# A change to a kernel

A Trainium2 kernel in Tile for eight cores. Each change is traced through the code before it is run; then its result is given, and at the end why.

## The inputs

From the reference program:

~~~python
D_MODEL = 1024
BATCH = 1
SEQ = 1024
DEPTH = 2
A_HEAD_DIM = 64
A_WIDTH = D_MODEL // 2
A_HEADS = A_WIDTH // A_HEAD_DIM
A_DECAY_LORA = 32
A_ICLR_LORA = 32
A_COLS = 4 * A_WIDTH + A_DECAY_LORA + A_ICLR_LORA
A_GN_EPS = 64e-5
B_HEAD_DIM = 64
B_WIDTH = D_MODEL // 2
B_HEADS = B_WIDTH // B_HEAD_DIM
B_KV_HEADS = 2
B_GROUP = B_HEADS // B_KV_HEADS
B_KV_WIDTH = B_KV_HEADS * B_HEAD_DIM
B_COLS = 2 * B_WIDTH + 2 * B_KV_WIDTH
WINDOW = 128
BLOCK = 128
REL_BUCKETS = 32
REL_MAX_DIST = 128
C_KEY_DIM = 128
C_VAL_DIM = 128
C_HEADS = D_MODEL // C_KEY_DIM
C_WIDTH = C_HEADS * C_VAL_DIM
C_COLS = 4 * C_WIDTH
CHUNK = 64
NORM_EPS = 1e-6
NEG_INF = -1e30
kernel_name = 'hybrid_rwkv7_swa_hgrn2_trunk'
_drawn_inputs = setup_float32
def setup_float32(seed: int = 0) -> dict:
    key = jax.random.key(0)
    ks = jax.random.split(key, 23)
    def nrm(k, shape, scale):
        return jax.random.normal(k, shape, jnp.float32) * scale
    def gain(k, n):
        return 1.0 + nrm(k, (n,), 0.05)
    return {
        'x': nrm(ks[0], (BATCH, SEQ, D_MODEL), 1.0),
        'rel_bias_table': nrm(ks[1], (REL_BUCKETS, B_HEADS), 0.5),
        'lower_bounds': nrm(ks[2], (DEPTH, C_HEADS * C_KEY_DIM), 0.1),
        'l0_pre_norm': gain(ks[3], D_MODEL),
        'l0_post_norm': gain(ks[4], D_MODEL),
        'l0_w_in': nrm(ks[5], (D_MODEL, A_COLS + B_COLS), D_MODEL ** -0.5),
        'l0_w_out': nrm(ks[6], (A_WIDTH + B_WIDTH, D_MODEL), (A_WIDTH + B_WIDTH) ** -0.5),
        'a_mu': jax.random.uniform(ks[7], (A_COLS,), jnp.float32),
        'a_w0': jax.random.uniform(ks[8], (A_WIDTH,), jnp.float32, minval=-6.0, maxval=1.0),
        'a_w2': nrm(ks[9], (A_DECAY_LORA, A_WIDTH), 0.1),
        'a_a0': nrm(ks[10], (A_WIDTH,), 0.5),
        'a_a2': nrm(ks[11], (A_ICLR_LORA, A_WIDTH), A_ICLR_LORA ** -0.5),
        'a_k_k': 0.85 + nrm(ks[12], (A_WIDTH,), 0.05),
        'a_k_a': gain(ks[13], A_WIDTH),
        'a_r_k': nrm(ks[14], (A_HEADS, A_HEAD_DIM), 0.1),
        'a_ln_w': gain(ks[15], A_WIDTH),
        'a_ln_b': nrm(ks[16], (A_WIDTH,), 0.01),
        'b_sinks': nrm(ks[17], (B_HEADS,), 1.0),
        'l1_pre_norm': gain(ks[18], D_MODEL),
        'l1_post_norm': gain(ks[19], D_MODEL),
        'l1_w_in': nrm(ks[20], (D_MODEL, C_COLS), D_MODEL ** -0.5),
        'l1_w_out': nrm(ks[21], (C_WIDTH, D_MODEL), C_WIDTH ** -0.5),
        'c_norm_w': gain(ks[22], C_VAL_DIM),
    }
def setup_float32(seed=0):
    import zlib
    import numpy as np
    out = dict(_drawn_inputs(seed))
    spreads = {}
    factors = {'lower_bounds': 7.187, 'a_ln_b': 6.51, 'b_sinks': 8.0}
    for name, (base, spread) in spreads.items():
        noise = np.random.default_rng([zlib.crc32(name.encode()), seed]).standard_normal(out[name].shape)
        drawn = base * np.exp(spread * noise) if base else spread * noise
        out[name] = __import__('jax').numpy.asarray(drawn.astype(out[name].dtype))
    for name, factor in factors.items():
        out[name] = (out[name] * factor).astype(out[name].dtype)
    return out
def setup_inputs():
    return {k: jnp.asarray(v).astype(jnp.bfloat16) for k, v in setup_float32(0).items()}
~~~

## The kernel

This version passes the check below. Parts that the changes do not touch are left out, as marked.

~~~python
import math
import numpy as np
import ml_dtypes
import concourse.bass as bass
import concourse.tile as tile
from concourse import mybir
BF = mybir.dt.bfloat16
F32 = mybir.dt.float32
ALU = mybir.AluOpType
AF = mybir.ActivationFunctionType
AX = mybir.AxisListType.X
ET = mybir.EngineType
ALLC = ("core_a", "core_b", "hbm")
GROUPS = [list(range(8))]
LSET = "natural_log_exp_and_others"
SSET = "silu_and_others"
NEG = -1e30
def input_shard_spec():
    v = (ALLC,)
    return {
        "x": (None, ALLC, None),
        "rel_bias_table": (None, ALLC),
# ... lines 23 to 33 left out
    }
def _bucket(d):
    big = 16 + (np.log(np.maximum(d, 1).astype(np.float32) / np.float32(16))
                / np.float32(math.log(8.0)) * np.float32(16)).astype(np.int32)
    return np.where(d < 16, d, np.minimum(big, 31))
def _consts():
    p = np.arange(128)
    f = np.arange(128)
# ... lines 42 to 74 left out
def kernel(tc, ins, outs):
    nc = tc.nc
    V, S, P, T = nc.vector, nc.scalar, nc.gpsimd, nc.tensor
    out = outs[0]
    cfull, coff, conehot = _consts()
    cdram = nc.inline_tensor(cfull, name="cmats")
    odram = nc.inline_tensor(conehot, name="conehot")
    e2dram = nc.dram_tensor("e2scratch", [512], BF)
    from contextlib import ExitStack
    with ExitStack() as es:
        cp = es.enter_context(tc.sbuf_pool(name="cp", bufs=1))
        psp = es.enter_context(tc.psum_pool(name="psp", bufs=5))
        psa = es.enter_context(tc.psum_pool(name="psa", bufs=3))
        hp = es.enter_context(tc.sbuf_pool(name="hp", bufs=1))
        _n = [0]
        def ps(shape, dt=F32):
            _n[0] += 1
            return psp.tile(shape, dt, tag="bank", name=f"ps{_n[0]}")
        def pa(shape, dt=F32):
            _n[0] += 1
            return psa.tile(shape, dt, tag="abank", name=f"pa{_n[0]}")
        cur = [cp]
        def sb(shape, dt=BF, name=None, tag=None):
            _n[0] += 1
            kw = {"tag": tag} if tag else {}
            return cur[0].tile(shape, dt, name=(name or "t") + str(_n[0]), **kw)
        def order(first, then):
            tc.add_manual_dep(then.ins, first.ins.name,
                              mybir.DependencyInfo(mybir.DependencyClass.NoSync, mybir.DependencyReason.DATA),
                              reason="table order")
        layer0 = es.enter_context(ExitStack())
        xs = sb([128, 1024], BF, "xs")
        nc.sync.dma_start(out=xs[:], in_=ins["x"][0])
        cm = sb([128, cfull.shape[1]], BF, "cm")
        nc.scalar.dma_start(out=cm[:, 0:128], in_=cdram[:, 0:128])
        S.preload_act_table_set(LSET)
        def C(k):
            o, n = coff[k]
            return cm[:, o:o + n]
        rowsA = sb([16, 128], BF, "rowsA")
        nc.scalar.dma_start(out=rowsA[0:8, :], in_=ins["l0_pre_norm"][:].rearrange("(k p) -> k p", p=128))
        nc.scalar.dma_start(out=rowsA[8:16, :], in_=ins["l1_pre_norm"][:].rearrange("(k p) -> k p", p=128))
        spid = nc.sync.partition_id()
        mu = ins["a_mu"]
        w0v = ins["l0_w_in"][:, :].rearrange("(k p) c -> p k c", p=128)
        W0 = sb([128, 8, 9, 64], BF, "W0")
        kvh = nc.sync.snap(spid >> 2)
        offs = [None, spid * 64 + 512, spid * 64, spid * 64 + 1024, spid * 64 + 1600,
                spid * 64 + 2112, kvh * 64 + 2624, kvh * 64 + 2752, spid * 64 + 2880]
        LORA, GK, GR, GV, GG, GQ, GKB, GVB, GGB = range(9)
        def loadw(g):
            o = offs[g]
            s = w0v[:, :, 1536:1600] if o is None else w0v[:, :, bass.ds(o, 64)]
            nc.sync.dma_start(out=W0[:, :, g, :], in_=s)
        rows = sb([16, 2, 64], BF, "rows")
        loadw(LORA)
        loadw(GK)
        nc.sync.dma_start(out=rows[0:3], in_=mu[0:1536].rearrange("(r c) -> r c", r=3)[:, bass.ds(spid * 64, 64)]
                          .unsqueeze(1).to_broadcast([3, 2, 64]))
        nc.sync.dma_start(out=rows[4:5], in_=mu[bass.ds(spid * 64 + 1600, 64)].unsqueeze(0).unsqueeze(0)
                          .to_broadcast([1, 2, 64]))
        loadw(GR)
        loadw(GV)
        def dup(ap):
            return ap.unsqueeze(0).unsqueeze(0).to_broadcast([1, 2, 64])
        nc.scalar.dma_start(out=rows[3:4], in_=dup(mu[1536:1600]))
        for r, nme in ((5, "a_w0"), (6, "a_a0"), (7, "a_k_k"), (8, "a_k_a"), (10, "a_ln_w"), (11, "a_ln_b")):
            nc.scalar.dma_start(out=rows[r:r + 1], in_=dup(ins[nme][:]))
        nc.scalar.dma_start(out=rows[9:10], in_=dup(ins["a_r_k"][:, :].flatten()))
        nc.scalar.dma_start(out=rows[12:13].rearrange("r a b -> r (a b)"), in_=ins["c_norm_w"][:].unsqueeze(0))
        nc.scalar.dma_start(out=rows[13:15].rearrange("r a b -> r (a b)"), in_=ins["lower_bounds"][:, :])
        nc.scalar.dma_start(out=rows[15:16].rearrange("r a b -> r (a b)"), in_=ins["c_norm_w"][:].unsqueeze(0))
        lw = sb([128, 2, 64], BF, "lw")
        P.memset(lw[:], 0.0)
        for h in range(2):
            nc.scalar.dma_start(out=lw[h * 64:h * 64 + 32, 0, :], in_=ins["a_w2"][:, :])
            nc.scalar.dma_start(out=lw[h * 64 + 32:h * 64 + 64, 1, :], in_=ins["a_a2"][:, :])
        oh = sb([33, 384], BF, "oh")
        nc.sync.dma_start(out=oh[:], in_=odram[:, :])
        tabc = sb([33, 1], BF, "tabc")
        P.memset(tabc[32:33, :], NEG)
        nc.sync.dma_start(out=tabc[0:32, :], in_=ins["rel_bias_table"][:, :])
        sink = sb([128, 1], BF, "sink")
        nc.sync.dma_start(out=sink[:], in_=ins["b_sinks"][:].partition_broadcast(128))
        nc.sync.dma_start(out=cm[:, 128:], in_=cdram[:, 128:])
        for g in (GG, GGB, GQ, GKB, GVB):
            loadw(g)
        kc = sb([128, 4], F32, "kc")
        for i, vv in enumerate((1e-6, 64e-5)):
            V.memset(kc[:, i:i + 1], vv)
        EPS, GEPS = kc[:, 0:1], kc[:, 1:2]
# ... lines 166 to 168 left out
        zer = sb([128, 128], BF, "zer")
        P.memset(zer[:], 0.0)
        ident = C("ident")
        prA_ps = pa([128, 16], BF)
        T.transpose(out=prA_ps[:], in_=rowsA[:], identity=ident[0:16, 0:16])
        prA = sb([128, 16], F32, "prA")
        V.tensor_copy(prA[:], prA_ps[:])
        def rms_fin(ss, name):
            r = sb([128, 1], F32, name + "r")
            S.activation(r[:], ss, AF.Ln, scale=1.0 / 1024, bias=EPS)
            e = S.activation(r[:], r[:], AF.Exp, scale=-0.5)
            return r, e
        def norm_T(src, r, pre0, name):
            hT = []
            for q in range(2):
                xn = sb([128, 512], BF, name + "n")
                V.tensor_scalar(xn[:], src[:, q * 512:q * 512 + 512], r[:], None, op0=ALU.mult)
                tp = ps([128, 4, 128], BF)
                for k in range(4):
                    T.transpose(out=tp[:, k, :], in_=xn[:, k * 128:k * 128 + 128], identity=ident)
                h = sb([128, 4, 128], BF, name + "T")
                if q == 0:
                    V.tensor_tensor(h[:], tp[:], prA[:, pre0:pre0 + 4].unsqueeze(2).to_broadcast([128, 4, 128]),
                                    op=ALU.mult)
                else:
                    for k in range(4):
                        S.activation(h[:, k], tp[:, k], AF.Copy, scale=prA[:, pre0 + 4 + k:pre0 + 5 + k])
                hT.append(h)
            return hT
        def allgather2(src, name):
            dst = [hp.tile([128, 8, 512], BF, name=f"{name}{q}", tag=f"H{q}") for q in range(2)]
            with tc.collective(replica_groups=GROUPS, shared_outs=[d[:] for d in dst], sems=2) as cc:
                incs = [cc.remote_dma_broadcast_einops(dst[q][:], src[q][:].rearrange("p k t -> p (k t)"),
                                                       remote_sem=cc.sems[q], repeat="R p f -> S p R f")
                        for q in range(2)]
                for q in range(2):
                    cc.wait_inc(cc.sems[q], incs[q], acquire=[dst[q][:]])
            v = [d[:].rearrange("p s (k t) -> p s k t", k=4) for d in dst]
            return dst, lambda k, s: v[k // 4][:, s, k % 4, :]
        def alltoall(src, name):
            dst = sb([128, 8, 128], BF, name)
            with tc.collective(replica_groups=GROUPS, shared_outs=[dst[:]], sems=1) as cc:
                (recv,) = cc.sems
                inc = cc.remote_dma_broadcast_einops(dst[:], src.rearrange("p (s f) -> p s f", s=8),
                                                     remote_sem=recv, rearrange="R p S f -> S p R f")
                cc.wait_inc(recv, inc, acquire=[dst[:]])
            return dst
        def warm(src, n):
            p = pa([128, 512])
            for i in range(n):
                T.matmul(p[:], lhsT=ident, rhs=src, start=(i == 0), stop=(i == n - 1))
            return p
        cur[0] = layer0.enter_context(tc.sbuf_pool(name="l0p", bufs=1))
        junk = sb([128, 1024], BF, "junk")
        ssx = sb([128, 1], F32, "ssx")
        S.activation(junk[:], xs[:], AF.Square, accum_out=ssx[:])
        rx, rxe = rms_fin(ssx[:], "x")
        hT0 = norm_T(xs[:], rx, 0, "h0")
        pre = S.preload_act_table_set("exp_and_others")
        order(rxe, pre)
        Hd, H0 = allgather2(hT0, "H0")
        wps = warm(hT0[0][:].rearrange("p k t -> p (k t)"), 16)
        pr_ps = pa([128, 16], BF)
        T.transpose(out=pr_ps[:], in_=rows[:].rearrange("r a b -> r (a b)"), identity=ident[0:16, 0:16])
        prm = cp.tile([128, 16], F32, name="prm")
        V.tensor_copy(prm[:], pr_ps[:])
        def prc(i):
            return prm[:, i:i + 1]
        omu = sb([128, 8], F32, "omu")
        V.tensor_scalar(omu[:, 0:5], prm[:, 0:5], -1.0, 1.0, op0=ALU.mult, op1=ALU.add)
        hb = sb([128, 8], F32, "hb")
        V.tensor_scalar(hb[:, 0:2], prm[:, 5:7], 0.5, None, op0=ALU.mult)
        V.tensor_scalar(hb[:, 2:3], prc(8), 0.5, None, op0=ALU.mult)
        V.tensor_scalar(hb[:, 3:4], prc(8), -0.5, 1.0, op0=ALU.mult, op1=ALU.add)
        V.tensor_scalar(hb[:, 4:7], prm[:, 9:12], 0.5, None, op0=ALU.mult)
        nsk = sb([128, 1], F32, "nsk")
        V.tensor_scalar(nsk[:], sink[:], -1.0, None, op0=ALU.mult)
        e2p = pa([1, 384])
        T.matmul(e2p[:, 0:384], lhsT=tabc[:], rhs=oh[:], start=True, stop=True)
        e2s = sb([1, 384], BF, "e2s")
# ... lines 249 to 256 left out
        wout0 = cp.tile([128, 8, 1024], BF, name="wout0")
        wp0 = cp.tile([128, 1024], BF, name="wp0")
        W1 = cp.tile([128, 8, 4, 128], BF, name="W1")
        wout1 = cp.tile([128, 8, 1024], BF, name="wout1")
        wp1 = cp.tile([128, 1024], BF, name="wp1")
# ... lines 262 to 267 left out
        nc.sync.dma_start(out=wp0[:], in_=ins["l0_post_norm"][:].partition_broadcast(128))
        w1v = ins["l1_w_in"][:, :].rearrange("(k p) c -> p k c", p=128)
        for g in (1, 0, 2, 3):
            nc.sync.dma_start(out=W1[:, :, g, :], in_=w1v[:, :, bass.ds(spid * 128 + g * 1024, 128)])
        nc.sync.dma_start(out=wout1[:], in_=ins["l1_w_out"][:, :].rearrange("(r p) c -> p r c", p=128))
        nc.sync.dma_start(out=wp1[:], in_=ins["l1_post_norm"][:].partition_broadcast(128))
        HS = [slice(0, 64), slice(64, 128)]
        Hall = [d[:].rearrange("p s (k t) -> p s k t", k=4) for d in Hd]
        def proj_part(p, g, kh):
            for k in range(kh * 4, kh * 4 + 4):
                for h in range(2):
                    T.matmul(p[HS[h], :], lhsT=W0[:, k, g, :], rhs=Hall[kh][:, 4 * h:4 * h + 4, k % 4, :],
                             start=(k == 0), stop=(k == 7))
        MU = {GR: 0, GK: 1, GV: 2, LORA: 3, GG: 4}
        def shifted(g, p):
            m = MU[g]
            sf = sb([128, 514], F32, f"sf{g}_", tag=f"sf{g % 2}")
            S.activation(sf[:, 1:513], p[:], AF.Copy, scale=prm[:, m:m + 1])
            P.memset(sf[0:64, 0:1], 0.0)
            P.tensor_copy(sf[64:128, 0:1], sf[0:64, 512:513])
            o = sb([128, 512], BF, f"f{g}_")
            V.scalar_tensor_tensor(o[:], p[:], omu[:, m:m + 1], sf[:, 0:512], op0=ALU.mult, op1=ALU.add)
            return o
        def j8(t):
            return t[:].rearrange("p (j t) -> p j t", j=8)
        crit = [LORA, GK, GR, GV]
        pcr = {g: ps([128, 512]) for g in crit}
        for kh in range(2):
            for g in crit:
                proj_part(pcr[g], g, kh)
        tanhs = []
        fl = shifted(LORA, pcr[LORA])
        lt = sb([128, 512], BF, "lt")
        tanhs.append(S.activation(lt[:], fl[:], AF.Tanh))
        zw = ps([128, 512])
        for h in range(2):
            T.matmul(zw[HS[h], :], lhsT=lw[HS[h], 0, :], rhs=lt[HS[h], :], start=True, stop=True)
        thw = sb([128, 512], F32, "thw")
        tanhs.append(S.activation(thw[:], zw[:], AF.Tanh, scale=0.5, bias=hb[:, 0:1]))
        za = ps([128, 512])
        for h in range(2):
# ... lines 309 to 351 left out
        AR = sb([128, 2, 8, 64], BF, "AR")
# ... lines 353 to 355 left out
        kh = sb([128, 8, 64], BF, "kh")
        SB_ = sb([128, 8, 2, 64], BF, "SB")
        SK_ = sb([128, 8, 2, 64], BF, "SK")
        LT = [sb([128, 8, 64], BF, "LT") for _ in range(6)]
        vt = sb([128, 8, 64], BF, "vt")
        RHS = sb([128, 8, 128], BF, "RHS")
        bht = sb([128, 8, 64], BF, "bht")
        kht = sb([128, 8, 64], BF, "kht")
        dD = sb([128, 8, 64], BF, "dD")
        i64 = C("id64")
        JS = [slice(0, 4), slice(4, 8)]
        def tr64(src3, pool=ps):
            tp = pool([128, 8, 64], BF)
            for j in range(8):
                for h in range(2):
                    T.transpose(out=tp[HS[h], j, :], in_=src3[HS[h], j, :], identity=ident[HS[h], HS[h]])
            return tp
        def lev(k):
            return C("lev")[:, k * 64:k * 64 + 64].unsqueeze(1).to_broadcast([128, 4, 64])
        def score(lh, q):
            p = ps([128, 4, 2, 64])
            for jj in range(4):
                j = q * 4 + jj
                for h in range(2):
                    T.matmul(p[HS[h], jj], lhsT=lh[HS[h], j, :], rhs=AR[HS[h], :, j, :], start=True, stop=True)
            return p
        Tm = [sb([128, 4, 64], BF, f"Tm{q}") for q in range(2)]
        TT = [sb([128, 4, 64], BF, f"TT{q}") for q in range(2)]
        for q in range(2):
# ... lines 385 to 390 left out
            NT = SB_[:, js, 0, :]
            V.tensor_tensor(LT[0][:, js], NT, lev(0), op=ALU.mult)
            V.tensor_tensor(TT[q][:], LT[0][:, js], i64.unsqueeze(1).to_broadcast([128, 4, 64]), op=ALU.add)
            for k in range(1, 6):
                (V if k < 2 else P).tensor_tensor(LT[k][:, js], NT, lev(k), op=ALU.mult)
        def with_ident(lhs, rhs, q, off):
            p = ps([128, 4, 64])
            for j in range(4):
                for h in range(2):
                    T.matmul(p[HS[h], j, :], lhsT=i64[HS[h], :], rhs=i64[HS[h], :], start=True, stop=False)
                    T.matmul(p[HS[h], j, :], lhsT=lhs[HS[h], off + j, :],
                             rhs=(rhs[HS[h], j, :] if rhs is not None else i64[HS[h], :]), start=False, stop=True)
            return p
        def plain(lhs, rhs):
            p = ps([128, 4, 64])
            for j in range(4):
                for h in range(2):
                    T.matmul(p[HS[h], j, :], lhsT=lhs[HS[h], j, :], rhs=rhs[HS[h], j, :], start=True, stop=True)
            return p
        def ev(q, dst, src):
            if q == 0:
                V.tensor_copy(dst, src)
            else:
                S.activation(dst, src, AF.Copy)
        for q in range(2):
            ev(q, Tm[q][:], with_ident(LT[0], None, q, q * 4)[:])
        for k in range(1, 6):
            X = [sb([128, 4, 64], BF, f"X{q}") for q in range(2)]
# ... lines 419 to 448 left out
        WU = sb([128, 8, 128], BF, "WU")
        GT = sb([128, 8, 64], BF, "GT")
        Hs = sb([128, 8, 128], F32, "Hs")
        P.memset(Hs[:, :, 0:64], 0.0)
        RT = sb([128, 8, 64], BF, "RT")
        for q in range(2):
            p = ps([128, 4, 128])
            for jj in range(4):
                for h in range(2):
                    T.matmul(p[HS[h], jj, :], lhsT=TT[q][HS[h], jj, :], rhs=RHS[HS[h], q * 4 + jj, :],
                             start=True, stop=True)
            ev(q, WU[:, JS[q]], p[:])
        for q in range(2):
            pG = ps([128, 4, 64])
            pH = ps([128, 4, 64])
            for jj in range(4):
                j = q * 4 + jj
                for h in range(2):
                    T.matmul(pG[HS[h], jj, :], lhsT=i64[HS[h], :], rhs=dD[HS[h], j, :], start=True, stop=False)
                    T.matmul(pG[HS[h], jj, :], lhsT=WU[HS[h], j, 0:64], rhs=bht[HS[h], j, :], start=False, stop=True)
                for h in range(2):
                    T.matmul(pH[HS[h], jj, :], lhsT=kht[HS[h], j, :], rhs=vt[HS[h], j, :], start=True, stop=False)
                    T.matmul(pH[HS[h], jj, :], lhsT=bht[HS[h], j, :], rhs=WU[HS[h], j, 64:128], start=False, stop=True)
            ev(q, GT[:, JS[q]], pG[:])
            ev(1 - q, Hs[:, JS[q], 64:128], pH[:])
        Ms = sb([128, 9, 128], BF, "Ms")
        P.memset(Ms[:, 0, 64:128], 0.0)
        P.memset(Ms[0:64, 0, 0:64], 0.0)
        P.tensor_copy(Ms[64:128, 0, 0:64], i64[64:128, :])
        for j in range(8):
            pm = ps([128, 128])
            for h in range(2):
                T.matmul(pm[HS[h], :], lhsT=GT[HS[h], j, :], rhs=Ms[HS[h], j, :], start=True, stop=True)
            V.tensor_tensor(Ms[:, j + 1, :], pm[:], Hs[:, j, :], op=ALU.add)
        pR = ps([128, 8, 64])
        for j in range(8):
# ... lines 485 to 509 left out
        YT = sb([128, 1024], BF, "YT")
# ... lines 511 to 514 left out
        GH = [slice(0, 256), slice(256, 512)]
# ... lines 516 to 525 left out
        for q in range(2):
            S.activation(gr[:, GH[q]], vps[q][:], AF.Ln, scale=1.0 / 64, bias=GEPS)
            S.activation(gr[:, GH[q]], gr[:, GH[q]], AF.Exp, scale=-0.5)
        def proj_full(g):
            p = pa([128, 512])
            for kh_ in range(2):
                proj_part(p, g, kh_)
            return p
# ... lines 534 to 545 left out
        pre = S.preload_act_table_set(LSET)
        for t in tanhs:
            order(t, pre)
        for q in range(2):
            V.scalar_tensor_tensor(yn[:, GH[q]], ycs[q][:], hb[:, 5:6], gr[:, GH[q]], op0=ALU.mult, op1=ALU.mult)
            V.tensor_tensor(yn[:, GH[q]], yn[:, GH[q]], bv[:, GH[q]], op=ALU.add)
            for h in range(2):
                V.tensor_tensor(YT[0:64, h * 512 + q * 256:h * 512 + q * 256 + 256], yn[HS[h], GH[q]],
                                sga[HS[h], GH[q]], op=ALU.mult)
        pq = proj_full(GQ)
        qs = sb([128, 512], BF, "qs")
        S.activation(qs[:], pq[:], AF.Copy, scale=0.125)
        pk = proj_full(GKB)
        kt = sb([128, 5, 128], BF, "kt")
        S.activation(kt[:, 1:5, :], pk[:].rearrange("p (a b) -> p a b", a=4), AF.Copy)
        P.tensor_copy(kt[64:128, 0, :], kt[0:64, 4, :])
        P.memset(kt[0:64, 0, :], 0.0)
        pv = proj_full(GVB)
        vb = sb([128, 512], BF, "vb")
        S.activation(vb[:], pv[:], AF.Copy)
        tv = pa([128, 4, 128], BF)
        for i in range(4):
            T.transpose(out=tv[:, i, :], in_=vb[:, i * 128:i * 128 + 128], identity=ident)
        vtok = sb([128, 4, 128], BF, "vtok")
        V.tensor_copy(vtok[:], tv[:])
        pmat = sb([128, 8, 256], BF, "pmat")
        mx = sb([128, 8], F32, "mx")
        nm = sb([128, 8], F32, "nm")
# ... lines 574 to 577 left out
        for i0 in (0, 2):
            for h in range(2):
# ... lines 580 to 583 left out
                for u in range(2):
                    i = i0 + u
                    T.matmul(sp[:, u, :], lhsT=C("anti"), rhs=btile[:], start=True, stop=False)
                    if first and u == 0:
                        T.matmul(sp[:, u, 0:128], lhsT=C("anti"), rhs=ngt[:], start=False, stop=False)
                    T.matmul(sp[:, u, :], lhsT=qs[HS[h], i * 128:i * 128 + 128],
                             rhs=kt[HS[h], i:i + 2, :].rearrange("p a b -> p (a b)"), start=False, stop=True)
                V.reduce_max(mx[:, bs], sp[:], axis=AX)
                V.tensor_scalar(nm[:, bs], mx[:, bs], -1.0, nsk[:], op0=ALU.mult, op1=ALU.min)
                for u in range(2):
                    S.activation(pmat[:, b0 + u, :], sp[:, u, :], AF.Exp, bias=nm[:, b0 + u:b0 + u + 1],
                                 accum_out=sm[:, b0 + u:b0 + u + 1])
                S.activation(esk[:, bs], nm[:, bs], AF.Exp, bias=sink[:])
                V.tensor_tensor(sm[:, bs], sm[:, bs], esk[:, bs], op=ALU.add)
# ... lines 598 to 608 left out
                for u in range(2):
                    b = b0 + u
                    for a in range(2):
                        if b == 0 and a == 0:
                            continue
                        vbk = b - 1 + a
                        T.matmul(ov[HS[h], u * 128:u * 128 + 128],
                                 lhsT=vtok[:, vbk % 4, (vbk // 4) * 64:(vbk // 4) * 64 + 64],
                                 rhs=ptT[:, b, a], start=(a == 0 or b == 0), stop=(a == 1))
                V.tensor_tensor(YT[64:128, b0 * 128:b0 * 128 + 256], ov[HS[h], :], sgb[HS[h], i0 * 128:i0 * 128 + 256],
                                op=ALU.mult)
        def out_proj(YT, wout, wp, xres, name, odt, pool=None):
            YR = alltoall(YT[:], name + "yr")
# ... lines 622 to 632 left out
            xo = (pool or cur[0]).tile([128, 1024], odt, name=name + "xo")
# ... lines 634 to 639 left out
        x1 = out_proj(YT, wout0, wp0, xs, "o0", BF, cp)
        layer0.close()
        cur[0] = es.enter_context(tc.sbuf_pool(name="l1p", bufs=1, reuse_waits="tile"))
        junk1 = sb([128, 1024], BF, "junk1")
        ss1 = sb([128, 4], F32, "ss1")
        for q in range(2):
            cs = slice(q * 512, q * 512 + 512)
            S.activation(junk1[:, cs], x1[:, cs], AF.Square, accum_out=ss1[:, q:q + 1])
        V.tensor_tensor(ss1[:, 2:3], ss1[:, 0:1], ss1[:, 1:2], op=ALU.add)
        r1, r1e = rms_fin(ss1[:, 2:3], "x1")
        hT1 = norm_T(x1[:], r1, 8, "h1")
        pre = S.preload_act_table_set(SSET)
        order(r1e, pre)
        Hd1, _ = allgather2(hT1, "H1")
        warm(hT1[0][:].rearrange("p k t -> p (k t)"), 16)
        H1 = [d[:].rearrange("p s (k t) -> p s k t", k=4) for d in Hd1]
        tanh1 = []
        lbt = sb([128, 4], F32, "lbt")
        V.tensor_tensor(lbt[:, 0:1], prc(14), prc(13), op=ALU.subtract)
        tanh1.append(S.activation(lbt[:, 0:1], lbt[:, 0:1], AF.Tanh, scale=0.5))
        V.tensor_scalar(lbt[:, 1:2], lbt[:, 0:1], -0.25, 0.25, op0=ALU.mult, op1=ALU.add)
        V.tensor_scalar(lbt[:, 2:3], lbt[:, 0:1], 0.25, 0.75, op0=ALU.mult, op1=ALU.add)
        V.tensor_scalar(lbt[:, 3:4], lbt[:, 1:2], -1.0, None, op0=ALU.mult)
        def part1(p, g, q, kh):
            for k in range(kh * 4, kh * 4 + 4):
                T.matmul(p[:], lhsT=W1[:, k, g, :], rhs=H1[kh][:, 4 * q:4 * q + 4, k % 4, :], start=(k == 0), stop=(k == 7))
        fq = [(1, 0), (1, 1), (0, 0), (0, 1)]
        pfq = [ps([128, 512]) for _ in fq]
# ... lines 668 to 670 left out
        CS = [slice(0, 512), slice(512, 1024)]
# ... lines 672 to 677 left out
        pre = S.preload_act_table_set(LSET)
# ... lines 679 to 693 left out
        BS = [slice(0, 4), slice(4, 8)]
        def fl2(t, q):
            return t[:, BS[q]].rearrange("p a b -> p (a b)")
        for q in range(2):
# ... lines 698 to 723 left out
        SC = sb([128, 8, 128], BF, "SC")
        Z = sb([128, 8, 128], F32, "Z")
# ... lines 726 to 750 left out
        gcl = sb([128, 1024], F32, "gcl")
        sig = sb([128, 1024], F32, "sig")
        sg1 = sb([128, 1024], BF, "sg1")
        for q in range(2):
            p = pa([128, 512])
            for kh_ in range(2):
                part1(p, 3, q, kh_)
            cs = CS[q]
            V.tensor_scalar(gcl[:, cs], p[:], -80.0, None, op0=ALU.max)
            S.activation(sig[:, cs], gcl[:, cs], AF.Exp, scale=-1.0)
            S.activation(sig[:, cs], sig[:, cs], AF.Ln, bias=1.0)
            S.activation(sig[:, cs], sig[:, cs], AF.Exp, scale=-1.0)
            V.scalar_tensor_tensor(sg1[:, cs], gcl[:, cs], prc(12), sig[:, cs], op0=ALU.mult, op1=ALU.mult)
        o16 = sb([128, 1024], BF, "o16")
        YT1 = sb([128, 1024], BF, "YT1")
        rs = sb([128, 1024], F32, "rs")
        on = sb([128, 1024], BF, "on")
# ... lines 768 to 784 left out
        FIN = [hp.tile([128, 8, 512], BF, name=f"FIN{q}", tag=f"H{q}") for q in range(2)]
        with tc.collective(replica_groups=GROUPS, shared_outs=[f[:] for f in FIN], sems=2) as cc:
            incs = [cc.remote_dma_broadcast_einops(FIN[q][:], xo[:, CS[q]], remote_sem=cc.sems[q],
                                                   repeat="R p f -> S p R f") for q in range(2)]
            for q in range(2):
                cc.wait_inc(cc.sems[q], incs[q], acquire=[FIN[q][:]])
        ov_ = out[0].rearrange("(r p) f -> p r f", r=8)
        for q, e in enumerate((nc.sync, nc.scalar)):
            e.dma_start(out=ov_[:, :, CS[q]], in_=FIN[q][:])
~~~

## The check

Each version is built for the chip and then run in the instruction-level simulator with its race detector on. The run must end, and the outputs must be finite and agree with the reference within bounds. A version can fail by a data race, a semaphore race, a deadlock, NaN or inf, wrong values, a read of memory that it has not written, or a refusal by the build. The simulator fills memory that was never written with NaN and refuses most reads of bytes that still belong to an earlier tile. Tile gives a tile its slot at its first write; tiles of one tag take their slots in the order in which the code first writes them, while other ready work may be reordered; a deadlock over slots is found when the kernel is built. The race detector takes semaphore waits and drains, with what follows from them, as order. Queue order serves between TensorE's matmuls and transposes, except in the row-tile case below; on another engine it does not order a compute instruction's write after an earlier compute instruction's read, whatever the distance. It also counts as data races, when nothing orders them, two engines on one PSUM bank and 32-partition quadrant, reads included; two matmuls from different row tiles of one tiling mode into one bank and quadrant; and two Pool instructions in which different Q7 cores both read or both write the same 16 partitions, the cores being counted from each operand's start partition. A wait on an engine's compute instruction covers its earlier compute instructions. Most reads of SBUF or PSUM bytes last written under another tensor's name are refused, padding included.

## Change 1, to the kernel above

~~~diff
--- before.py
+++ after.py
@@ -113,42 +113,36 @@
             return cm[:, o:o + n]
         rowsA = sb([16, 128], BF, "rowsA")
         nc.scalar.dma_start(out=rowsA[0:8, :], in_=ins["l0_pre_norm"][:].rearrange("(k p) -> k p", p=128))
-        nc.scalar.dma_start(out=rowsA[8:16, :], in_=ins["l1_pre_norm"][:].rearrange("(k p) -> k p", p=128))
-        spid = nc.sync.partition_id()
         mu = ins["a_mu"]
         w0v = ins["l0_w_in"][:, :].rearrange("(k p) c -> p k c", p=128)
-        W0 = sb([128, 8, 9, 64], BF, "W0")
-        kvh = nc.sync.snap(spid >> 2)
-        offs = [None, spid * 64 + 512, spid * 64, spid * 64 + 1024, spid * 64 + 1600,
-                spid * 64 + 2112, kvh * 64 + 2624, kvh * 64 + 2752, spid * 64 + 2880]
-        LORA, GK, GR, GV, GG, GQ, GKB, GVB, GGB = range(9)
-        def loadw(g):
-            o = offs[g]
-            s = w0v[:, :, 1536:1600] if o is None else w0v[:, :, bass.ds(o, 64)]
-            nc.sync.dma_start(out=W0[:, :, g, :], in_=s)
+        LORA, GR, GK, GV, GG, GQ, GGB = range(7)
+        W0 = sb([128, 8, 7, 64], BF, "W0")
+        WKV = sb([128, 8, 256], BF, "WKV")
         rows = sb([16, 2, 64], BF, "rows")
-        loadw(LORA)
-        loadw(GK)
+        def dup(ap):
+            return ap.unsqueeze(0).unsqueeze(0).to_broadcast([1, 2, 64])
+        nc.sync.dma_start(out=W0[:, :, LORA, :], in_=w0v[:, :, 1536:1600])
+        nc.sync.dma_start(out=WKV[:], in_=w0v[:, :, 2624:2880])
+        spid = nc.sync.partition_id()
+        nc.scalar.dma_start(out=rows[3:4], in_=dup(mu[1536:1600]))
+        nc.sync.dma_start(out=W0[:, :, GR, :], in_=w0v[:, :, bass.ds(spid * 64, 64)])
+        nc.sync.dma_start(out=W0[:, :, GK, :], in_=w0v[:, :, bass.ds(spid * 64 + 512, 64)])
+        nc.sync.dma_start(out=W0[:, :, GV, :], in_=w0v[:, :, bass.ds(spid * 64 + 1024, 64)])
         nc.sync.dma_start(out=rows[0:3], in_=mu[0:1536].rearrange("(r c) -> r c", r=3)[:, bass.ds(spid * 64, 64)]
                           .unsqueeze(1).to_broadcast([3, 2, 64]))
-        nc.sync.dma_start(out=rows[4:5], in_=mu[bass.ds(spid * 64 + 1600, 64)].unsqueeze(0).unsqueeze(0)
-                          .to_broadcast([1, 2, 64]))
-        loadw(GR)
-        loadw(GV)
-        def dup(ap):
-            return ap.unsqueeze(0).unsqueeze(0).to_broadcast([1, 2, 64])
-        nc.scalar.dma_start(out=rows[3:4], in_=dup(mu[1536:1600]))
-        for r, nme in ((5, "a_w0"), (6, "a_a0"), (7, "a_k_k"), (8, "a_k_a"), (10, "a_ln_w"), (11, "a_ln_b")):
-            nc.scalar.dma_start(out=rows[r:r + 1], in_=dup(ins[nme][:]))
-        nc.scalar.dma_start(out=rows[9:10], in_=dup(ins["a_r_k"][:, :].flatten()))
-        nc.scalar.dma_start(out=rows[12:13].rearrange("r a b -> r (a b)"), in_=ins["c_norm_w"][:].unsqueeze(0))
-        nc.scalar.dma_start(out=rows[13:15].rearrange("r a b -> r (a b)"), in_=ins["lower_bounds"][:, :])
-        nc.scalar.dma_start(out=rows[15:16].rearrange("r a b -> r (a b)"), in_=ins["c_norm_w"][:].unsqueeze(0))
+        for r, nme in ((5, "a_w0"), (6, "a_a0"), (7, "a_k_k"), (8, "a_k_a")):
+            nc.sync.dma_start(out=rows[r:r + 1], in_=dup(ins[nme][:]))
         lw = sb([128, 2, 64], BF, "lw")
         P.memset(lw[:], 0.0)
-        for h in range(2):
-            nc.scalar.dma_start(out=lw[h * 64:h * 64 + 32, 0, :], in_=ins["a_w2"][:, :])
-            nc.scalar.dma_start(out=lw[h * 64 + 32:h * 64 + 64, 1, :], in_=ins["a_a2"][:, :])
+        nc.sync.dma_start(out=lw[0:32, 0, :], in_=ins["a_w2"][:, :])
+        nc.sync.dma_start(out=lw[32:64, 1, :], in_=ins["a_a2"][:, :])
+        nc.sync.dma_start(out=rows[4:5], in_=dup(mu[bass.ds(spid * 64 + 1600, 64)]))
+        nc.sync.dma_start(out=cm[:, 128:], in_=cdram[:, 128:])
+        nc.sync.dma_start(out=rows[9:10], in_=dup(ins["a_r_k"][:, :].flatten()))
+        for r, nme in ((10, "a_ln_w"), (11, "a_ln_b")):
+            nc.sync.dma_start(out=rows[r:r + 1], in_=dup(ins[nme][:]))
+        for g, o in ((GG, 1600), (GQ, 2112), (GGB, 2880)):
+            nc.sync.dma_start(out=W0[:, :, g, :], in_=w0v[:, :, bass.ds(spid * 64 + o, 64)])
         oh = sb([33, 384], BF, "oh")
         nc.sync.dma_start(out=oh[:], in_=odram[:, :])
         tabc = sb([33, 1], BF, "tabc")
@@ -156,9 +150,10 @@
         nc.sync.dma_start(out=tabc[0:32, :], in_=ins["rel_bias_table"][:, :])
         sink = sb([128, 1], BF, "sink")
         nc.sync.dma_start(out=sink[:], in_=ins["b_sinks"][:].partition_broadcast(128))
-        nc.sync.dma_start(out=cm[:, 128:], in_=cdram[:, 128:])
-        for g in (GG, GGB, GQ, GKB, GVB):
-            loadw(g)
+        rows1 = sb([12, 128], BF, "rows1")
+        nc.sync.dma_start(out=rows1[0:8, :], in_=ins["l1_pre_norm"][:].rearrange("(k p) -> k p", p=128))
+        nc.sync.dma_start(out=rows1[8:9, :], in_=ins["c_norm_w"][:].unsqueeze(0))
+        nc.sync.dma_start(out=rows1[9:11, :], in_=ins["lower_bounds"][:, :])
         kc = sb([128, 4], F32, "kc")
         for i, vv in enumerate((1e-6, 64e-5)):
             V.memset(kc[:, i:i + 1], vv)
@@ -169,16 +164,16 @@
         zer = sb([128, 128], BF, "zer")
         P.memset(zer[:], 0.0)
         ident = C("ident")
-        prA_ps = pa([128, 16], BF)
-        T.transpose(out=prA_ps[:], in_=rowsA[:], identity=ident[0:16, 0:16])
-        prA = sb([128, 16], F32, "prA")
+        prA_ps = pa([128, 8], BF)
+        T.transpose(out=prA_ps[:], in_=rowsA[0:8, :], identity=ident[0:8, 0:8])
+        prA = sb([128, 8], F32, "prA")
         V.tensor_copy(prA[:], prA_ps[:])
         def rms_fin(ss, name):
             r = sb([128, 1], F32, name + "r")
             S.activation(r[:], ss, AF.Ln, scale=1.0 / 1024, bias=EPS)
             e = S.activation(r[:], r[:], AF.Exp, scale=-0.5)
             return r, e
-        def norm_T(src, r, pre0, name):
+        def norm_T(src, r, pw, name):
             hT = []
             for q in range(2):
                 xn = sb([128, 512], BF, name + "n")
@@ -188,11 +183,11 @@
                     T.transpose(out=tp[:, k, :], in_=xn[:, k * 128:k * 128 + 128], identity=ident)
                 h = sb([128, 4, 128], BF, name + "T")
                 if q == 0:
-                    V.tensor_tensor(h[:], tp[:], prA[:, pre0:pre0 + 4].unsqueeze(2).to_broadcast([128, 4, 128]),
+                    V.tensor_tensor(h[:], tp[:], pw[:, 0:4].unsqueeze(2).to_broadcast([128, 4, 128]),
                                     op=ALU.mult)
                 else:
                     for k in range(4):
-                        S.activation(h[:, k], tp[:, k], AF.Copy, scale=prA[:, pre0 + 4 + k:pre0 + 5 + k])
+                        S.activation(h[:, k], tp[:, k], AF.Copy, scale=pw[:, 4 + k:5 + k])
                 hT.append(h)
             return hT
         def allgather2(src, name):
@@ -223,17 +218,52 @@
         ssx = sb([128, 1], F32, "ssx")
         S.activation(junk[:], xs[:], AF.Square, accum_out=ssx[:])
         rx, rxe = rms_fin(ssx[:], "x")
-        hT0 = norm_T(xs[:], rx, 0, "h0")
+        hT0 = norm_T(xs[:], rx, prA, "h0")
         pre = S.preload_act_table_set("exp_and_others")
         order(rxe, pre)
-        Hd, H0 = allgather2(hT0, "H0")
-        wps = warm(hT0[0][:].rearrange("p k t -> p (k t)"), 16)
+        HS = [slice(0, 64), slice(64, 128)]
+        lsend = sb([128, 128], BF, "lsend")
+        lp = ps([128, 128])
+        for k in range(8):
+            for h in range(2):
+                T.matmul(lp[HS[h], :], lhsT=W0[:, k, LORA, :], rhs=hT0[k // 4][:, k % 4, :], start=(k == 0), stop=(k == 7))
+        V.tensor_copy(lsend[:], lp[:])
+        kvsend = sb([128, 8, 192], BF, "kvsend")
+        vp0 = ps([128, 128])
+        for k in range(8):
+            T.matmul(vp0[:], lhsT=hT0[k // 4][:, k % 4, :], rhs=WKV[:, k, 128:256], start=(k == 0), stop=(k == 7))
+        for g in range(2):
+            kp0 = ps([128, 128])
+            for k in range(8):
+                for h in range(2):
+                    T.matmul(kp0[HS[h], :], lhsT=WKV[:, k, g * 64:g * 64 + 64], rhs=hT0[k // 4][:, k % 4, :],
+                             start=(k == 0), stop=(k == 7))
+            V.tensor_copy(kvsend[:, g * 4:g * 4 + 4, 0:128], kp0[:].unsqueeze(1).to_broadcast([128, 4, 128]))
+            V.tensor_copy(kvsend[:, g * 4:g * 4 + 4, 128:192],
+                          vp0[:, g * 64:g * 64 + 64].unsqueeze(1).to_broadcast([128, 4, 64]))
+        Hd = [hp.tile([128, 8, 512], BF, name=f"H0{q}", tag=f"H{q}") for q in range(2)]
+        LG = sb([128, 8, 128], BF, "LG")
+        KV = sb([128, 8, 192], BF, "KV")
+        with tc.collective(replica_groups=GROUPS, shared_outs=[Hd[0][:], Hd[1][:], LG[:], KV[:]], sems=4) as cc:
+            incs = []
+            for sem, d, sr in ((0, Hd[0], hT0[0][:].rearrange("p k t -> p (k t)")), (1, LG, lsend[:]),
+                               (2, Hd[1], hT0[1][:].rearrange("p k t -> p (k t)"))):
+                incs.append(cc.remote_dma_broadcast_einops(d[:], sr, remote_sem=cc.sems[sem], repeat="R p f -> S p R f"))
+            incs.append(cc.remote_dma_broadcast_einops(KV[:], kvsend[:], remote_sem=cc.sems[3],
+                                                       rearrange="R p S f -> S p R f"))
+            for sem, d in enumerate((Hd[0], LG, Hd[1], KV)):
+                cc.wait_inc(cc.sems[sem], incs[sem], acquire=[d[:]])
+        wps = warm(hT0[0][:].rearrange("p k t -> p (k t)"), 9)
         pr_ps = pa([128, 16], BF)
         T.transpose(out=pr_ps[:], in_=rows[:].rearrange("r a b -> r (a b)"), identity=ident[0:16, 0:16])
         prm = cp.tile([128, 16], F32, name="prm")
         V.tensor_copy(prm[:], pr_ps[:])
         def prc(i):
             return prm[:, i:i + 1]
+        prB_ps = pa([128, 16], BF)
+        T.transpose(out=prB_ps[:, 0:11], in_=rows1[0:11, :], identity=ident[0:11, 0:11])
+        prB = cp.tile([128, 16], F32, name="prB")
+        V.tensor_copy(prB[:, 0:11], prB_ps[:, 0:11])
         omu = sb([128, 8], F32, "omu")
         V.tensor_scalar(omu[:, 0:5], prm[:, 0:5], -1.0, 1.0, op0=ALU.mult, op1=ALU.add)
         hb = sb([128, 8], F32, "hb")
@@ -241,6 +271,10 @@
         V.tensor_scalar(hb[:, 2:3], prc(8), 0.5, None, op0=ALU.mult)
         V.tensor_scalar(hb[:, 3:4], prc(8), -0.5, 1.0, op0=ALU.mult, op1=ALU.add)
         V.tensor_scalar(hb[:, 4:7], prm[:, 9:12], 0.5, None, op0=ALU.mult)
+        V.tensor_copy(lw[64:128], lw[0:64])
+        dmu = sb([128, 2, 128], BF, "dmu")
+        V.tensor_scalar(dmu[:, 0], ident, omu[:, 3:4], None, op0=ALU.mult)
+        V.tensor_scalar(dmu[:, 1], ident, prm[:, 3:4], None, op0=ALU.mult)
         nsk = sb([128, 1], F32, "nsk")
         V.tensor_scalar(nsk[:], sink[:], -1.0, None, op0=ALU.mult)
         e2p = pa([1, 384])
@@ -271,14 +305,13 @@
             nc.sync.dma_start(out=W1[:, :, g, :], in_=w1v[:, :, bass.ds(spid * 128 + g * 1024, 128)])
         nc.sync.dma_start(out=wout1[:], in_=ins["l1_w_out"][:, :].rearrange("(r p) c -> p r c", p=128))
         nc.sync.dma_start(out=wp1[:], in_=ins["l1_post_norm"][:].partition_broadcast(128))
-        HS = [slice(0, 64), slice(64, 128)]
         Hall = [d[:].rearrange("p s (k t) -> p s k t", k=4) for d in Hd]
         def proj_part(p, g, kh):
             for k in range(kh * 4, kh * 4 + 4):
                 for h in range(2):
                     T.matmul(p[HS[h], :], lhsT=W0[:, k, g, :], rhs=Hall[kh][:, 4 * h:4 * h + 4, k % 4, :],
                              start=(k == 0), stop=(k == 7))
-        MU = {GR: 0, GK: 1, GV: 2, LORA: 3, GG: 4}
+        MU = {GR: 0, GK: 1, GV: 2, GG: 4}
         def shifted(g, p):
             m = MU[g]
             sf = sb([128, 514], F32, f"sf{g}_", tag=f"sf{g % 2}")
@@ -290,15 +323,25 @@
             return o
         def j8(t):
             return t[:].rearrange("p (j t) -> p j t", j=8)
-        crit = [LORA, GK, GR, GV]
+        crit = [GK, GR, GV]
         pcr = {g: ps([128, 512]) for g in crit}
-        for kh in range(2):
-            for g in crit:
-                proj_part(pcr[g], g, kh)
+        for g in crit:
+            proj_part(pcr[g], g, 0)
+        LGf = LG[:].rearrange("p s t -> p (s t)")
+        flp = ps([128, 512])
+        for h in range(2):
+            T.matmul(flp[HS[h], :], lhsT=dmu[HS[h], 0, HS[h]], rhs=LGf[HS[h], h * 512:h * 512 + 512], start=True, stop=False)
+            if h == 0:
+                T.matmul(flp[HS[h], 1:512], lhsT=dmu[HS[h], 1, HS[h]], rhs=LGf[HS[h], 0:511], start=False, stop=True)
+            else:
+                T.matmul(flp[HS[h], :], lhsT=dmu[HS[h], 1, HS[h]], rhs=LGf[HS[h], 511:1023], start=False, stop=True)
+        fl = sb([128, 512], BF, "fl")
+        V.tensor_copy(fl[:], flp[:])
+        for g in crit:
+            proj_part(pcr[g], g, 1)
         tanhs = []
-        fl = shifted(LORA, pcr[LORA])
         lt = sb([128, 512], BF, "lt")
-        tanhs.append(S.activation(lt[:], fl[:], AF.Tanh))
+        tanhs.append(S.activation(lt[:], flp[:], AF.Tanh))
         zw = ps([128, 512])
         for h in range(2):
             T.matmul(zw[HS[h], :], lhsT=lw[HS[h], 0, :], rhs=lt[HS[h], :], start=True, stop=True)
@@ -395,11 +438,12 @@
                 (V if k < 2 else P).tensor_tensor(LT[k][:, js], NT, lev(k), op=ALU.mult)
         def with_ident(lhs, rhs, q, off):
             p = ps([128, 4, 64])
+            T.matmul(p[:], lhsT=ident, rhs=i64.unsqueeze(1).to_broadcast([128, 4, 64]), start=True, stop=False)
             for j in range(4):
                 for h in range(2):
-                    T.matmul(p[HS[h], j, :], lhsT=i64[HS[h], :], rhs=i64[HS[h], :], start=True, stop=False)
                     T.matmul(p[HS[h], j, :], lhsT=lhs[HS[h], off + j, :],
-                             rhs=(rhs[HS[h], j, :] if rhs is not None else i64[HS[h], :]), start=False, stop=True)
+                             rhs=(rhs[HS[h], j, :] if rhs is not None else i64[HS[h], :]), start=False, stop=(j == 3),
+                             skip_group_check=True)
             return p
         def plain(lhs, rhs):
             p = ps([128, 4, 64])
@@ -461,11 +505,12 @@
         for q in range(2):
             pG = ps([128, 4, 64])
             pH = ps([128, 4, 64])
+            T.matmul(pG[:], lhsT=ident, rhs=dD[:, JS[q]], start=True, stop=False)
             for jj in range(4):
                 j = q * 4 + jj
                 for h in range(2):
-                    T.matmul(pG[HS[h], jj, :], lhsT=i64[HS[h], :], rhs=dD[HS[h], j, :], start=True, stop=False)
-                    T.matmul(pG[HS[h], jj, :], lhsT=WU[HS[h], j, 0:64], rhs=bht[HS[h], j, :], start=False, stop=True)
+                    T.matmul(pG[HS[h], jj, :], lhsT=WU[HS[h], j, 0:64], rhs=bht[HS[h], j, :], start=False, stop=(jj == 3),
+                             skip_group_check=True)
                 for h in range(2):
                     T.matmul(pH[HS[h], jj, :], lhsT=kht[HS[h], j, :], rhs=vt[HS[h], j, :], start=True, stop=False)
                     T.matmul(pH[HS[h], jj, :], lhsT=bht[HS[h], j, :], rhs=WU[HS[h], j, 64:128], start=False, stop=True)
@@ -474,7 +519,7 @@
         Ms = sb([128, 9, 128], BF, "Ms")
         P.memset(Ms[:, 0, 64:128], 0.0)
         P.memset(Ms[0:64, 0, 0:64], 0.0)
-        P.tensor_copy(Ms[64:128, 0, 0:64], i64[64:128, :])
+        V.tensor_copy(Ms[64:128, 0, 0:64], i64[64:128, :])
         for j in range(8):
             pm = ps([128, 128])
             for h in range(2):
@@ -555,19 +600,6 @@
         pq = proj_full(GQ)
         qs = sb([128, 512], BF, "qs")
         S.activation(qs[:], pq[:], AF.Copy, scale=0.125)
-        pk = proj_full(GKB)
-        kt = sb([128, 5, 128], BF, "kt")
-        S.activation(kt[:, 1:5, :], pk[:].rearrange("p (a b) -> p a b", a=4), AF.Copy)
-        P.tensor_copy(kt[64:128, 0, :], kt[0:64, 4, :])
-        P.memset(kt[0:64, 0, :], 0.0)
-        pv = proj_full(GVB)
-        vb = sb([128, 512], BF, "vb")
-        S.activation(vb[:], pv[:], AF.Copy)
-        tv = pa([128, 4, 128], BF)
-        for i in range(4):
-            T.transpose(out=tv[:, i, :], in_=vb[:, i * 128:i * 128 + 128], identity=ident)
-        vtok = sb([128, 4, 128], BF, "vtok")
-        V.tensor_copy(vtok[:], tv[:])
         pmat = sb([128, 8, 256], BF, "pmat")
         mx = sb([128, 8], F32, "mx")
         nm = sb([128, 8], F32, "nm")
@@ -586,8 +618,12 @@
                     T.matmul(sp[:, u, :], lhsT=C("anti"), rhs=btile[:], start=True, stop=False)
                     if first and u == 0:
                         T.matmul(sp[:, u, 0:128], lhsT=C("anti"), rhs=ngt[:], start=False, stop=False)
-                    T.matmul(sp[:, u, :], lhsT=qs[HS[h], i * 128:i * 128 + 128],
-                             rhs=kt[HS[h], i:i + 2, :].rearrange("p a b -> p (a b)"), start=False, stop=True)
+                    if first and u == 0:
+                        T.matmul(sp[:, u, 128:256], lhsT=qs[HS[h], i * 128:i * 128 + 128], rhs=KV[HS[h], 0, 0:128],
+                                 start=False, stop=True)
+                    else:
+                        T.matmul(sp[:, u, :], lhsT=qs[HS[h], i * 128:i * 128 + 128],
+                                 rhs=KV[HS[h], b0 + u - 1:b0 + u + 1, 0:128], start=False, stop=True)
                 V.reduce_max(mx[:, bs], sp[:], axis=AX)
                 V.tensor_scalar(nm[:, bs], mx[:, bs], -1.0, nsk[:], op0=ALU.mult, op1=ALU.min)
                 for u in range(2):
@@ -613,7 +649,7 @@
                             continue
                         vbk = b - 1 + a
                         T.matmul(ov[HS[h], u * 128:u * 128 + 128],
-                                 lhsT=vtok[:, vbk % 4, (vbk // 4) * 64:(vbk // 4) * 64 + 64],
+                                 lhsT=KV[:, vbk, 128:192],
                                  rhs=ptT[:, b, a], start=(a == 0 or b == 0), stop=(a == 1))
                 V.tensor_tensor(YT[64:128, b0 * 128:b0 * 128 + 256], ov[HS[h], :], sgb[HS[h], i0 * 128:i0 * 128 + 256],
                                 op=ALU.mult)
@@ -647,7 +683,7 @@
             S.activation(junk1[:, cs], x1[:, cs], AF.Square, accum_out=ss1[:, q:q + 1])
         V.tensor_tensor(ss1[:, 2:3], ss1[:, 0:1], ss1[:, 1:2], op=ALU.add)
         r1, r1e = rms_fin(ss1[:, 2:3], "x1")
-        hT1 = norm_T(x1[:], r1, 8, "h1")
+        hT1 = norm_T(x1[:], r1, prB, "h1")
         pre = S.preload_act_table_set(SSET)
         order(r1e, pre)
         Hd1, _ = allgather2(hT1, "H1")
@@ -655,8 +691,9 @@
         H1 = [d[:].rearrange("p s (k t) -> p s k t", k=4) for d in Hd1]
         tanh1 = []
         lbt = sb([128, 4], F32, "lbt")
-        V.tensor_tensor(lbt[:, 0:1], prc(14), prc(13), op=ALU.subtract)
+        V.tensor_tensor(lbt[:, 0:1], prB[:, 10:11], prB[:, 9:10], op=ALU.subtract)
         tanh1.append(S.activation(lbt[:, 0:1], lbt[:, 0:1], AF.Tanh, scale=0.5))
+        order(pre, tanh1[0])
         V.tensor_scalar(lbt[:, 1:2], lbt[:, 0:1], -0.25, 0.25, op0=ALU.mult, op1=ALU.add)
         V.tensor_scalar(lbt[:, 2:3], lbt[:, 0:1], 0.25, 0.75, op0=ALU.mult, op1=ALU.add)
         V.tensor_scalar(lbt[:, 3:4], lbt[:, 1:2], -1.0, None, op0=ALU.mult)
@@ -760,7 +797,7 @@
             S.activation(sig[:, cs], gcl[:, cs], AF.Exp, scale=-1.0)
             S.activation(sig[:, cs], sig[:, cs], AF.Ln, bias=1.0)
             S.activation(sig[:, cs], sig[:, cs], AF.Exp, scale=-1.0)
-            V.scalar_tensor_tensor(sg1[:, cs], gcl[:, cs], prc(12), sig[:, cs], op0=ALU.mult, op1=ALU.mult)
+            V.scalar_tensor_tensor(sg1[:, cs], gcl[:, cs], prB[:, 8:9], sig[:, cs], op0=ALU.mult, op1=ALU.mult)
         o16 = sb([128, 1024], BF, "o16")
         YT1 = sb([128, 1024], BF, "YT1")
         rs = sb([128, 1024], F32, "rs")
~~~

### Trace

1. Hunks in diff order, contents only.
- Loads: `W0` goes from nine 64-column groups to seven; `WKV` [128, 8, 256] is new. Group numbers become LORA 0, GR 1, GK 2, GV 3, GG 4, GQ 5, GGB 6. The `rows` loads are reissued, `lw` loads only its lower half, and `cm[:, 128:]` moves earlier.
- `rows1` [12, 128] is new, loaded in 0:8, 8:9 and 9:11.
- `prA` shrinks to [128, 8]; `norm_T` takes the scale tile.
- Local LORA, K and V projections into `lp`, `vp0`, `kp0` (tag "bank"); `lsend`, `kvsend`, `LG`, `KV`; one collective with four semaphores; `prB`.
- Upper half of `lw` by a Vector copy; `dmu`.
- `crit` drops LORA; `flp` does the token shift on TensorE.
- `with_ident` and `pG` open a bank with one full matmul; one `Ms` copy moves from Pool to Vector.
- `kt`, `vb`, `vtok` are removed; scores and values read `KV`.
- Layer 1 reads `prB`; `order(pre, tanh1[0])` is added.

2. `rowsA`. The load of `rowsA[8:16]` is gone. Does any reader still touch rows 8 to 15? The transpose now has `in_=rowsA[0:8, :]` with `ident[0:8, 0:8]`, giving [128, 8]. `norm_T` reads columns 0:4 and 4..7. The unwritten half has no printed reader.

3. `rows`, written row by row in the new code: `rows[0:3]` (mu), `rows[3:4]`, `rows[4:5]`, rows 5, 6, 7, 8 from the first loop, `rows[9:10]`, then rows 10 and 11. The removed lines wrote `rows[12:13]`, `rows[13:15]` and `rows[15:16]`. Rows 12, 13, 14 and 15 therefore have no printed writer.

4. Who reads them? The unchanged line is `T.transpose(out=pr_ps[:], in_=rows[:].rearrange("r a b -> r (a b)"), identity=ident[0:16, 0:16])`. It reads all 16 partitions, each 128 bf16 elements, so 4 x 256 bytes were never written. `rows` sits in `cp`, a bufs=1 pool opened first, and it is the sole holder of its slot, so the bytes are virgin and the simulator holds NaN there.
Could a hidden line fill them? Lines 166 to 168 are left out, lie after the loads and are outside the diff. In the earlier version all 16 rows were loaded, including row 15 with a second copy of `c_norm_w` that no printed line reads, so that row existed only to be filled. A fill in lines 166 to 168 would have overwritten loaded data in that version.

5. Does the NaN matter, given that only prm columns 0 to 11 are used now? A PE transpose is a matmul against the identity, by the Trainium skill's TensorE page: `out = in.T @ identity`. If computed arithmetically, each output column sums over all 16 rows, and NaN times 0 is NaN in every column. If passed through exactly, columns 12 to 15 of `prm` still hold NaN after `V.tensor_copy(prm[:], pr_ps[:])`. Either way the transpose itself consumes unwritten memory, which the check names as a failure.

6. `rows1`: loaded 0:8, 8:9, 9:11; the transpose reads `rows1[0:11, :]` into `prB_ps[:, 0:11]`, and the copy takes 0:11. Row 11 is never read. Column 8 is `c_norm_w`, and columns 9 and 10 are the two lower bounds, so `prB[:, 10:11]` minus `prB[:, 9:10]` matches the old 14 minus 13.

7. `lw`: Pool zeroes it all, DMAs fill [0:32, 0] and [32:64, 1], then `V.tensor_copy(lw[64:128], lw[0:64])` copies the half. Zeros remain in the other slots, so the 64-row contraction is as before. Tile tracks the memset, DMA and copy by overlap.

8. Collective. Entries: incs[0] Hd[0], incs[1] LG, incs[2] Hd[1], incs[3] KV. The wait loop enumerates (Hd[0], LG, Hd[1], KV) with the same indices, so each semaphore has one increment source and one wait. `lsend` is [128, 128] repeated to all cores; `kvsend` [128, 8, 192] sends slice S to core S. Every slot of `kvsend` is written: g=0 fills 0:4, g=1 fills 4:8, columns 0:128 and 128:192.

9. PSUM slots, tag "bank", five. `lp`, `vp0`, `kp0` twice: at most four are unreleased, all evacuated by Vector copies that wait on nothing later. Then three `pcr`, `flp`, `zw` make five. `za` needs a release; `flp` is freed by the `fl` copy and `lt`, neither of which needs `za`. No cycle shows in the printed lines.

10. `flp` shift. For h=0, columns 1:512 add dmu[.,1] times LGf 0:511; for h=1 all 512 columns add LGf 511:1023. Column 0 gets only the (1-mu) term, which is the zero-history start. `lp` is duplicated on both halves, so `LGf[HS[1]]` is valid. Vector and Scalar both read `flp`'s bank; Tile serializes two engines on one bank within a tensor. h=0 and h=1 write different quadrants.

11. `with_ident`: the full matmul with `ident` writes both 64-row halves and sets the bits for all 256 columns. Later matmuls with start=False accumulate, and nothing clears the bank again. Different row tiles land in different quadrants: h=0 in partitions 0 to 63, h=1 in 64 to 127. `pG` follows the same form, with `dD[:, JS[q]]` as the seed. `pH` has its own bank.

12. Attention. In the printed lines b0 indexes `YT` and `pmat` blocks; for the first block (u=0) only column half 128:256 uses `KV[.., 0, ..]`, and the other half keeps bias plus `ngt`. For b0=4, u=0 the slice is blocks 3 to 4; for the last, b0=6, u=1, it is 6 to 7, inside eight. Values use `KV[:, vbk, 128:192]`, tokens by 64, for vbk 0 to 7. The zero block of `kt` needs no replacement. Whether the group check minds the first block's narrower stop cannot be read here.

13. Space: `WKV` 4096, `LG` 2048, `KV` 3072, `kvsend` 3072 and small tiles come in; `W0` loses 2048 and `kt`, `vb`, `vtok` go. The total cannot be formed from the printed lines. Layer 1's added edge `order(pre, tanh1[0])` points from an earlier instruction to a later one, and nothing printed makes `pre` or what it follows wait for `tanh1[0]`, so it closes no cycle.

14. Weighing. The collective, the bank arithmetic and the KV indices hold on the printed lines. The certain fault is step 4: `rows[12:16]` lost its writers while the transpose still takes `rows[:]`. No schedule avoids it. It comes early, before any layer 0 result. The forecast is a read of memory never written; the NaN that follows from it is the next most likely label.

Verdict before the run: it reads memory that it has not written, or goes out of bounds (chance of passing: 5 in 100).

### Result

The version produced NaN or inf.

~~~text
concourse.bass_interp.WorkerFailure: Worker process crashed during simulation: 1 (exit code 1), 2 (exit code 1), 3 (exit code 1), 4 (exit code 1), 5 (exit code 1), 6 (exit code 1), 7 (exit code 1), 8 (exit code 1)
Worker 1 raised bass_rust.NonfiniteError: pa35_287 has 512 nan elements, 25%
(The other workers' errors are in this exception's `raised`, and on stderr.)
~~~

## Why change 1 failed

Another version passed the same check. Against the failing version:

~~~diff
--- before.py
+++ after.py
@@ -255,9 +255,9 @@
                 cc.wait_inc(cc.sems[sem], incs[sem], acquire=[d[:]])
         wps = warm(hT0[0][:].rearrange("p k t -> p (k t)"), 9)
         pr_ps = pa([128, 16], BF)
-        T.transpose(out=pr_ps[:], in_=rows[:].rearrange("r a b -> r (a b)"), identity=ident[0:16, 0:16])
+        T.transpose(out=pr_ps[:, 0:12], in_=rows[0:12].rearrange("r a b -> r (a b)"), identity=ident[0:12, 0:12])
         prm = cp.tile([128, 16], F32, name="prm")
-        V.tensor_copy(prm[:], pr_ps[:])
+        V.tensor_copy(prm[:, 0:12], pr_ps[:, 0:12])
         def prc(i):
             return prm[:, i:i + 1]
         prB_ps = pa([128, 16], BF)
@@ -438,11 +438,11 @@
                 (V if k < 2 else P).tensor_tensor(LT[k][:, js], NT, lev(k), op=ALU.mult)
         def with_ident(lhs, rhs, q, off):
             p = ps([128, 4, 64])
-            T.matmul(p[:], lhsT=ident, rhs=i64.unsqueeze(1).to_broadcast([128, 4, 64]), start=True, stop=False)
+            T.matmul(p[:], lhsT=ident, rhs=i64.unsqueeze(1).to_broadcast([128, 4, 64]), start=True, stop=True)
             for j in range(4):
                 for h in range(2):
                     T.matmul(p[HS[h], j, :], lhsT=lhs[HS[h], off + j, :],
-                             rhs=(rhs[HS[h], j, :] if rhs is not None else i64[HS[h], :]), start=False, stop=(j == 3),
+                             rhs=(rhs[HS[h], j, :] if rhs is not None else i64[HS[h], :]), start=False, stop=True,
                              skip_group_check=True)
             return p
         def plain(lhs, rhs):
@@ -505,11 +505,11 @@
         for q in range(2):
             pG = ps([128, 4, 64])
             pH = ps([128, 4, 64])
-            T.matmul(pG[:], lhsT=ident, rhs=dD[:, JS[q]], start=True, stop=False)
+            T.matmul(pG[:], lhsT=ident, rhs=dD[:, JS[q]], start=True, stop=True)
             for jj in range(4):
                 j = q * 4 + jj
                 for h in range(2):
-                    T.matmul(pG[HS[h], jj, :], lhsT=WU[HS[h], j, 0:64], rhs=bht[HS[h], j, :], start=False, stop=(jj == 3),
+                    T.matmul(pG[HS[h], jj, :], lhsT=WU[HS[h], j, 0:64], rhs=bht[HS[h], j, :], start=False, stop=True,
                              skip_group_check=True)
                 for h in range(2):
                     T.matmul(pH[HS[h], jj, :], lhsT=kht[HS[h], j, :], rhs=vt[HS[h], j, :], start=True, stop=False)
~~~

The change deleted the loads of `rows[12:13]`, `rows[13:15]` and `rows[15:16]`, yet the transpose still took `in_=rows[:].rearrange("r a b -> r (a b)")`, all 16 rows. Rows 12 to 15 had no other printed writer, and the check fills unwritten memory with NaN.

The transpose puts row r in column r of `pr_ps = pa([128, 16], BF)`. Four bad rows give 4 x 128 = 512 NaN elements of 128 x 16 = 2048, which is 25%, as the message states. The message prints only `pa35_287`. Counted over the printed `sb`, `ps` and `pa` calls, `pr_ps` is the 34th name and `prB_ps` the 35th, and the left-out lines 166 to 168 can only raise these numbers. Of the `pa` tiles numbered up to there only these two have 2048 elements, and `prB_ps` receives 11 columns from rows that were all loaded, so the tile is `pr_ps`. The deciding rule, NaN in unwritten memory, comes from the check.

In the kernel before the change the four rows were loaded, row 15 with a second copy of `c_norm_w`, so the same transpose was safe. The repair transposes `rows[0:12]` with `ident[0:12, 0:12]` and copies 12 columns, so the unwritten rows are never read. That is a cure. The other lines that differ only set `stop=True` in `with_ident` and for `pG`; they write `ps` tiles and cannot touch the `pa` tile of the message.

No printed line reads `prm` columns 12 to 15: the gain and lower bounds now come from `prB`. On a chip those columns would hold leftover data that nothing printed uses. In the simulator the other twelve columns stay clean, so there only the checker objects.

The trace in hindsight. The cause was right, the outcome class was not: step 14 forecast "a read of memory never written", and the run reported NaN. Steps 3 to 5 decided the case: rows 12 to 15 without a writer, the transpose of `rows[:]`.

Step 5 says "Either way the transpose itself consumes unwritten memory, which the check names as a failure"; the read itself was not refused, and its NaN result was. Its second branch, NaN in columns 12 to 15 alone, is what 512 of 2048 shows; its first, NaN "in every column", did not happen.

Step 4 looked past left-out lines 166 to 168 and the result bears it out. The passing version keeps the printed score lines, which settles step 12's group-check doubt, and it builds, which settles step 13's space. Steps 9 and 10 hold: the passing version keeps their lines. Step 11's account of the bits does not rest on the `stop` flags, which differ.

To carry over. When a change drops some loads into a small packed tile, list the rows still written and compare them with every whole-tile read of it, transposes included: in the simulator a PE transpose passes never-written rows on as NaN, even into columns that nothing reads later.
